# A change to a kernel

A Trainium2 kernel in Tile. Each change is traced through the code before it is run; then its result is given, and at the end why.

## The inputs

From the reference program:

~~~python
D_MODEL = 2048
BATCH = 1
SEQ = 128
DEPTH = 2
DEC_BATCH = 1
DEC_SEQ = 512
PAST_LEN = 256
GRID_W = 64
HEAD_DIM = 128
Q_BLOCK = 128
WINDOW = 128
ROPE_THETA = 10000.0
EPS = 1e-6
NEG_INF = -1e30
N_EVEN = (DEPTH + 1) // 2
N_ODD = DEPTH // 2
MIX_W = D_MODEL
HALF_W = MIX_W // 2
A_HEADS = HALF_W // HEAD_DIM
A_KV = A_HEADS // 4
A_GROUP = A_HEADS // A_KV
A_W = A_HEADS * HEAD_DIM
A_KV_W = A_KV * HEAD_DIM
B_W = HALF_W
C_HEADS = HALF_W // (2 * HEAD_DIM)
C_V_DIM = 2 * HEAD_DIM
C_QK_W = 2 * C_HEADS * HEAD_DIM
C_W = C_HEADS * C_V_DIM
D_HEADS = HALF_W // HEAD_DIM
D_KV = D_HEADS // 4
D_GROUP = D_HEADS // D_KV
D_W = D_HEADS * HEAD_DIM
D_KV_W = D_KV * HEAD_DIM
EVEN_SPLIT = (A_W, A_KV_W, A_KV_W, A_W, B_W, B_W, B_W, B_W)
ODD_SPLIT = (C_QK_W, C_QK_W, C_W, C_W, D_W, D_KV_W, D_KV_W, D_W)
EVEN_IN = sum(EVEN_SPLIT)
ODD_IN = sum(ODD_SPLIT)
kernel_name = 'hybrid_diffusion_prefix_trunk_step'
~~~

The reference program's inputs, by name, type and shape:

~~~text
x_prompt: float32 [1, 128, 2048]
x_sample: float32 [1, 512, 2048]
cache_a_k: float32 [1, 1, 2, 256, 128]
cache_a_v: float32 [1, 1, 2, 256, 128]
cache_c_k: float32 [1, 1, 2, 4, 256, 128]
cache_c_v: float32 [1, 1, 4, 256, 256]
cache_d_k: float32 [1, 1, 2, 256, 128]
cache_d_v: float32 [1, 1, 2, 256, 128]
c: float32 [1, 2048]
c_ctx: float32 [2048]
norm_g: float32 [2, 2048]
ada_w: float32 [2, 2048, 6144]
ada_b: float32 [2, 6144]
ev_w_in: float32 [1, 2048, 6656]
ev_w_out: float32 [1, 2048, 2048]
a_q_norm: float32 [1, 128]
a_k_norm: float32 [1, 128]
a_sink: float32 [1, 8]
b_conv: float32 [1, 3, 1024]
od_w_in: float32 [1, 2048, 6656]
od_w_out: float32 [1, 2048, 2048]
c_q_norm: float32 [1, 128]
c_k_norm: float32 [1, 128]
c_lambda: float32 [1, 4, 128]
c_out_norm: float32 [1, 256]
d_q_norm: float32 [1, 128]
d_k_norm: float32 [1, 128]
~~~

## The kernel

This version passes the check below. Parts that the changes do not touch are left out, as marked.

~~~python
import math
from contextlib import ExitStack
import ml_dtypes
import numpy as np
import concourse.bass as bass
import concourse.tile as tile
from concourse import mybir
from concourse._compat import with_exitstack
F32 = mybir.dt.float32
F32R = mybir.dt.float32r
BF16 = mybir.dt.bfloat16
AF = mybir.ActivationFunctionType
# ... lines 13 to 16 left out
P = 128
D = 2048
KT = D // P
NS = 512
NP = 128
NT = NS + NP
HALF = NT // 2
# ... lines 24 to 31 left out
OD = {n: o for n, o in zip(("cq", "ck", "cv", "cg", "dq", "dk", "dv", "dg"),
                           (0, 1024, 2048, 3072, 4096, 5120, 5376, 5632))}
P_BUFS = 4
W_BUFS = 4
TRANS = [0, 3, 4, 5]
GRACE = 3
RAW_AHEAD = 5
SPLIT_AHEAD = 3
# ... lines 40 to 46 stand in the diff
    V, A, PE, G = nc.vector, nc.scalar, nc.tensor, nc.gpsimd
    const = ctx.enter_context(tc.tile_pool(name="const", bufs=1))
    hpool = ctx.enter_context(tc.tile_pool(name="h", bufs=1))
    wpool = ctx.enter_context(tc.tile_pool(name="w", bufs=W_BUFS))
    small = ctx.enter_context(tc.tile_pool(name="small", bufs=4))
    dram = ctx.enter_context(tc.tile_pool(name="scratch", bufs=1, space=DRAM))
    pproj = ctx.enter_context(tc.tile_pool(name="pproj", bufs=1, space=PSUM))
    pS = ctx.enter_context(tc.tile_pool(name="pS", bufs=1, space=PSUM))
    pT = ctx.enter_context(tc.tile_pool(name="pT", bufs=2, space=PSUM))
    def psT():
        return pT.tile([P, 512], F32, tag="T", name="T")
    def load_rows(dst, name):
        nc.sync.dma_start(dst, I[name][0].partition_broadcast(P))
    pools = {}
    def open_pool(name):
        pools[name] = tc.tile_pool(name=name, bufs=1, reuse_waits="tile")
        pools["cur"] = pools[name].__enter__()
    def close(name):
        pools.pop(name).__exit__(None, None, None)
# ... lines 66 to 68 left out
    sT = const.tile([P, KT, 32], F32, name="sT")
# ... lines 70 to 73 left out
    rows_a = wpool.tile([P, P], F32, tag="raw", name="rows_a")
    def x_load(b):
        src = I["x_sample"][0, b * P:(b + 1) * P, :] if b < 4 else I["x_prompt"][0]
        ts = []
        for g in range(2):
            ts.append(hpool.tile([P, 1024], F32, tag=f"h{15 - 2 * b - g}", name="xb"))
# ... lines 80 to 87 left out
    rows_b = wpool.tile([P, P], F32, tag="raw", name="rows_b")
# ... lines 89 to 96 left out
    th = wpool.tile([32, P], F32, tag="raw", name="th")
    A.activation(th, rows_a[0:32, :], AF.Tanh, scale=0.5)
    V.scalar_tensor_tensor(out=rows_a[0:32, :], in0=th, scalar=1.0, in1=rows_a[0:32, :],
                           op0=ALU.add, op1=ALU.mult)
# ... lines 101 to 129 left out
    def ada_on_pe(l, cb, h=0, n=4, spare=()):
        acc, m, wd = psT(), 2 if spare else 32 // n, n * P
        order, ws = list(range(KT)), []
# ... lines 133 to 159 left out
    def ada_on_dve(blocks, tags, parts=1, tie=lambda: None):
        wt, wd = tags[2:5], 512 // parts
        bufs = 3 if wt[0] == wt[1] else 1
        for l, cb in blocks:
# ... lines 164 to 196 left out
            ready.add((l, cb))
            yield
    ready = set()
    def need(l, n, fill):
        while (l, 8 + n // 4) not in ready:
            next(fill)
    def split(hi, lo, x):
        A.activation(hi, x, AF.Copy)
        V.tensor_sub(lo, x, hi)
    hs = {}
    def new_h(k):
# ... lines 208 to 216 stand in the diff
    def split_w(raw):
        wh = wpool.tile(raw.shape, F32R, tag="wh", name="wh")
        wl = wpool.tile(raw.shape, F32R, tag="wl", name="wl")
        split(wh, wl, raw)
        mark[0] = wl[:, 0, 0:1]
        return wh, wl
    HV = ((0, slice(0, HALF)), (1, slice(HALF, NT)))
    def proj_q(pp, part, qd, pos, halves=HV, alone=False, js=(0, 4)):
        wh, wl = part
        for half_i, sl in halves:
            ps = pp[half_i][:, 0:HALF]
            for j in range(*js):
                hi, lo = hs[qd * 4 + j]
                i = j - js[0]
                PE.matmul(ps, wh[:, i, :], hi[:, sl], start=(j == js[0] if alone else (pos == 0 and j == 0)), stop=False)
                PE.matmul(ps, wh[:, i, :], lo[:, sl], start=False, stop=False)
                PE.matmul(ps, wl[:, i, :], hi[:, sl], start=False, stop=(j == js[1] - 1 if alone else (pos == 3 and j == 3)))
    def new_pp(i):
        if i == 2:
            t = pS.tile([P, 1024], F32, tag="S", name="Sp")
            return t[:, 0:512], t[:, 512:1024]
        return tuple(pproj.tile([P, 512], F32, tag=f"p{h}{i}", name=f"p{h}") for h in "ab")
    prep, attn = [], []
    def advance(queue, n):
        for g in queue[:n]:
            if next(g, DONE) is DONE:
                queue.remove(g)
    def drain(queue):
        while queue:
            advance(queue, 1)
    credit, pace = [0.0], [0.0]
    def slot(fill=None, rate=0.0, steps=1.0):
        advance(prep, len(prep))
        pace[0] += steps
        while pace[0] >= 1.0:
            advance(attn, 1)
            pace[0] -= 1.0
        credit[0] += rate
        while credit[0] >= 1.0:
            next(fill, None)
            credit[0] -= 1.0
    def run_tiles(jobs, w_ap, make_h, fill=None, rate=0.0, ahead=None, order=(0, 1, 2, 3), before=None,
                  last=None, by_half=False, trans=[], grace=0, cut=None, summed=None, led=None, fill_from=0, lead_in=None, steps=lambda i: 1.0):
        if trans:
            lp = tc.tile_pool(name="lead", bufs=1, side="right")
            lead_pool = lp.__enter__()
            sums = {n: lead_pool.tile([P, NT], F32, name=f"sum{n}") for n in trans}
            held = [n for n in range(2 + len(trans)) if n not in trans]
            leads = [n for m in range(len(held) + 1) for n in trans[m:m + 1] + held[m:m + 1]]
            leads += trans[len(held) + 1:]
        else:
            leads, held, lp = list(range(min(3, len(jobs)) if make_h else 0)), [], None
        lead = len(leads)
        pps = {n: (sums[n][:, 0:HALF], sums[n][:, HALF:NT]) if n in trans
# ... lines 271 to 277 stand in the diff
            for hv in [HV[:1], HV[1:]] if by_half and pos == 0 else [HV]:
                for k in range(4 * qd + js[0], 4 * qd + js[1]):
                    make_h(k, hv) if by_half else make_h(k)
                for n in leads:
# ... lines 282 to 288 stand in the diff
                        for i, sl in HV:
                            if ui == 0:
                                A.copy(pps[n][i], pp[i][:, 0:HALF])
                            else:
                                V.tensor_add(pps[n][i], pps[n][i], pp[i][:, 0:HALF])
                        if summed:
                            summed(ui, n, pps[n])
                    else:
                        proj_q(pps[n], parts[n], qd, pos, hv, js=js)
                    advance(attn, 1)
        if led:
            led()
        quarters = [(col, qd) for col, _ in jobs[lead:] for qd in range(4)]
        raws, parts = {}, {}
        def run_ahead(t):
            for i in range(len(raws), min(t + RAW_AHEAD, len(quarters))):
                raws[i] = load_raw(w_ap, *quarters[i])
                j = len(parts)
                if j < t + SPLIT_AHEAD and j <= i:
                    parts[j] = split_w(raws[j])
            for j in range(len(parts), min(t + SPLIT_AHEAD, len(quarters))):
                parts[j] = split_w(raws[j])
        def begin(fn, pp):
            g = fn(pp)
            if g is not None:
                prep.append(g)
                advance(prep, 1)
        def settle():
            while pending:
                n = pending.pop(0)
                drain(prep)
# ... lines 320 to 322 left out
            drain(prep)
        pending = list(range(lead))
        if lead == len(jobs):
            def go_on():
# ... lines 327 to 339 left out
        for i in range(lead, len(jobs)):
# ... lines 341 to 362 left out
            drain(prep)
# ... lines 364 to 369 left out
    def run_pairs(cols, w_ap, mov, room, begin, part, done, tail):
# ... lines 371 to 411 left out
        ops, parts = {}, {}
        q1, z, u2, u4 = room
# ... lines 414 to 452 left out
        for i, (p, name) in enumerate(seq):
            ps, rows_ = pproj.tile([P, 512], F32, tag=f"p{'ab'[i % 2]}{i // 2 % 2}", name="pq")[:, 0:HALF], mov[MOV[name]]
            for h in range(2):
                wh, wl = parts[2 * i + h]
                for j in range(4):
                    hi, lo = rows_(4 * h + j)
# ... lines 459 to 477 left out
        s = ap.tile([P, NT], F32, tag="stg", name="stg", bufs=2)
        for i, sl in HV:
            A.copy(s[:, sl], pp[i][:, 0:HALF])
        return s
    def to_rows(src, sample):
        t = psT()
        for i, b in enumerate(range(4) if sample else (4,)):
# ... lines 485 to 488 left out
    def gate(ap, pp, dst):
        t = ap.tile([P, NT], F32, tag="stg", name="gt_t", bufs=2)
        for i, sl in HV:
            A.activation(t[:, sl], pp[i][:, 0:HALF], AF.Tanh, scale=0.5)
            V.scalar_tensor_tensor(out=dst[:, sl], in0=t[:, sl], scalar=1.0, in1=pp[i][:, 0:HALF],
                                   op0=ALU.add, op1=ALU.mult)
    def k_gen(ap, pp, tag, src, gain, new_out):
        raw = ap.tile([P, 2, P], F32, tag="ctxk", name="ctxk", bufs=1)
        nc.sync.dma_start(raw, src.rearrange("(c p) d -> p c d", p=P))
        x = stage(ap, pp)
# ... lines 499 to 505 stand in the diff
                A.activation(junk, t[:, i * P:(i + 1) * P], AF.Square, accum_out=ss[:, b:b + 1])
            if sample:
                V.tensor_mul(kg[:, 0:4, :], t.rearrange("p (b f) -> p b f", b=4),
# ... lines 509 to 511 left out
        r = small.tile([P, 5], F32, tag="r", name="r")
        V.tensor_scalar(ss, ss, 1.0 / P, EPS, ALU.mult, ALU.add)
# ... lines 514 to 516 left out
        m1 = ap.tile([P, 4, P], F32, tag="rp", name="m1", bufs=3)
        m2 = ap.tile([P, 4, P], F32, tag="rp", name="m2", bufs=3)
# ... lines 519 to 522 left out
        V.scalar_tensor_tensor(out=z[:, :, 0, :], in0=x[:, :, 1, :], scalar=-1.0, in1=sinR,
                               op0=ALU.mult, op1=ALU.mult)
# ... lines 525 to 528 left out
        drain(attn)
        hi, lo = (ap.tile([P, 896], F32R, tag=tag + t, name=tag + t) for t in "hl")
        st[tag] = (hi, lo)
# ... lines 532 to 539 left out
    def q_gen(ap, pp, tag, gain, then=None, wait=True):
        x = ap.tile([P, NT], F32, tag="stg", name="qx", bufs=2)
        sq = ap.tile([P, NT], F32, tag="stg", name="qsq", bufs=2)
        for i, sl in HV:
            A.activation(x[:, sl], pp[i][:, 0:HALF], AF.Copy, scale=gain)
            A.activation(sq[:, sl], pp[i][:, 0:HALF], AF.Square)
        sw = ap.tile([P, NS], F32, tag="rp", name="qsw", bufs=3)
# ... lines 547 to 549 left out
        m = ap.tile([P, NS], F32, tag="rp", name="qm", bufs=3)
# ... lines 551 to 554 left out
        for g, o in enumerate((0, 256, 384)):
            PE.matmul(ss[32 * g:32 * g + 32, 0:256], ones, sq[:, o:o + 256], start=True, stop=True,
                      tile_position=(0, 32 * g))
        sb = ap.tile([96, 256], F32, tag="qs", name="qs", bufs=1)
        A.copy(sb, ss[0:96, 0:256])
        if wait:
            yield
        t = psT()
        for j in range(2):
            PE.transpose(t[:, j * 96:(j + 1) * 96], sb[:, j * P:(j + 1) * P], ident[0:96, 0:96])
# ... lines 565 to 575 stand in the diff
        if then:
            attn.append(then())
    def ctx_v(ap, src, hi, lo, w):
        raw = ap.tile([P, 2, w], F32, tag="ctxv", name="ctxv", bufs=1)
        nc.sync.dma_start(raw, src.rearrange("(c p) d -> p c d", p=P))
        split(hi[:, 0:2, :], lo[:, 0:2, :], raw)
    def v_gen(ap, pp, src, new_out, w=P, j=0, then=None):
        x = stage(ap, pp)
        yield
        if j == 0:
            drain(attn)
            st["v"] = tuple(ap.tile([P, 7, w], F32R, tag=t, name=t) for t in ("vh", "vl"))
            ctx_v(ap, src, *st["v"], w)
        hi, lo = st["v"]
        cols = slice(j * P, (j + 1) * P)
# ... lines 591 to 599 left out
    def soft(ap, width, s, n, rsc, nsink=None, sink=None):
        nm = small.tile([P, 1], F32, tag="nm", name="nm")
        V.tensor_reduce(nm, s, axis=AX.X, op=ALU.max, negate=True)
# ... lines 603 to 606 left out
        p = ap.tile([P, width], F32, tag="P", name="p", bufs=P_BUFS)
# ... lines 608 to 616 left out
    def pt_group(ap, pieces):
# ... lines 618 to 621 left out
        hi = ap.tile([P, 512], F32R, tag="pth", name="pth", bufs=2)
        lo = ap.tile([P, 512], F32R, tag="ptl", name="ptl", bufs=2)
        split(hi[:, 0:n], lo[:, 0:n], t[:, 0:n])
        return hi, lo
    def scores(q, blk, k, segs, masks=()):
        s = pS.tile([P, 1024], F32, tag="S", name="S")
        bs = slice(blk * P, (blk + 1) * P)
        for dst, k0, n in segs:
            ms = [(m, o) for m, o in masks if dst <= o < dst + n]
            d, ks = s[:, dst:dst + n], slice(k0, k0 + n)
            PE.matmul(d, q[0][:, bs], k[0][:, ks], start=True, stop=False)
            PE.matmul(d, q[0][:, bs], k[1][:, ks], start=False, stop=False)
            PE.matmul(d, q[1][:, bs], k[0][:, ks], start=False, stop=not ms)
            for i, (m, o) in enumerate(ms):
                PE.matmul(s[:, o:o + P], identb, m, start=False, stop=(i == len(ms) - 1))
        return s
    PROMPT_SEGS = [(0, CTX + NS - P, 2 * P)]
    DENSE_SEGS = [(128, 0, 384), (512, 384, 384)]
    def blk_plan(blk, banded):
        if blk == 4:
            return PROMPT_SEGS, (), P, 2 * P, [6]
        if not banded:
            return DENSE_SEGS, (), 128, 896, [0, 1, 2, 3, 4, 5]
        lo_b, hi_b = max(0, blk - 1), min(3, blk + 1)
        nb = (hi_b - lo_b + 1) * P
        masks = []
        if blk > 0:
            masks.append((mask_lo, 512))
        if blk < 3:
# ... lines 651 to 659 stand in the diff
            last = len(plan(u)[4])
            for c0 in cs:
                if c0 < last:
                    pts[u, c0] = pt_group(ap, [p[:, c * P:(c + 1) * P] for c in range(c0, min(c0 + 2, last))
                                               for p in ps[u]])
        def weigh(u, cs):
            chunks = plan(u)[4]
            if u not in os:
                os[u] = psT()[:, 0:256]
            for c0 in cs:
                for i in range(c0, min(c0 + 2, len(chunks))):
                    c, js, pt = chunks[i], slice((i - c0) * 256, (i - c0) * 256 + 256), pts[u, c0]
                    PE.matmul(os[u], v[0][:, c, :], pt[0][:, js], start=(i == 0), stop=False)
                    PE.matmul(os[u], v[0][:, c, :], pt[1][:, js], start=False, stop=False)
                    PE.matmul(os[u], v[1][:, c, :], pt[0][:, js], start=False, stop=(i == len(chunks) - 1))
            if max(cs) + 2 >= len(chunks):
# ... lines 676 to 682 stand in the diff
            ps.setdefault(u, []).append(p)
        for u in range(6):
            if u >= 2 and len(plan(u - 2)[4]) > 4:
                weigh(u - 2, [4])
            if u < 5:
                score(u, 0)
            if u >= 1:
                groups(u - 1, [0, 2])
            yield
            if u < 5:
                score(u, 1)
            if u >= 1:
                weigh(u - 1, [0, 2])
                groups(u - 1, [4])
            if u < 5:
                yield
        done()
# ... lines 700 to 709 left out
    gains = {n: vec[:, 154 + i:155 + i] for i, n in enumerate(("a_q_norm", "c_q_norm", "d_q_norm"))}
    gains.update({n: gain_rows[:, i, :] for i, n in enumerate(("a_k_norm", "c_k_norm", "d_k_norm"))})
# ... lines 712 to 715 left out
    fill0 = ada_on_dve(ada_rest[:N_FILL0], ("acc0", "acc1", "adaw", "adaw", "adaw", "z"))
    fill1 = ada_on_dve(ada_rest[N_FILL0:], ("acc0", "acc1", "adaw", "adaw", "adaw", "adaw"), 2,
                       lambda: mark[-1])
    ydram = [dram.tile([P, NT], F32, name=f"yd{k}") for k in range(KT)]
# ... lines 720 to 726 stand in the diff
    def y_maker(tags, width, held=()):
        def make(k):
            if k in held:
                drain(attn)
                t = y[k]
            else:
                t = pools["cur"].tile([P, width], F32, tag=tags[k % len(tags)], name="yin", bufs=4 // len(tags))[:, 0:NT]
                nc.sync.dma_start(t, ydram[k])
            hi, lo = new_h(k)
            split(hi, lo, t)
# ... lines 737 to 741 left out
    def x_block(b, ts):
        s4 = small.tile([P, 2], F32, tag="s4", name="s4")
        for g in range(4):
# ... lines 745 to 750 left out
            if g % 2 == 0:
                junk = pS.tile([P, 1024], F32, tag="S", name="sqj")
                A.activation(junk, ts[g // 2], AF.Square, accum_out=s4[:, g // 2:g // 2 + 1])
        ss = small.tile([P, 1], F32, tag="nm", name="ssx")
        V.tensor_reduce(ss, s4, axis=AX.X, op=ALU.add)
# ... lines 756 to 776 left out
    def h0_maker(k):
        x = xT[k // 4][:, k % 4, :]
        t = h_t[k % 2]
        for sl, c in TOKS:
            V.scalar_tensor_tensor(out=t[:, sl], in0=x[:, sl], scalar=gsc[0][:, k, c:c + 1], in1=rows[:, sl],
                                   op0=ALU.mult, op1=ALU.mult)
        hi, lo = new_h(k)
        for sl, c in TOKS:
            A.activation(hi[:, sl], t[:, sl], AF.Identity, bias=mod[0][:, k, c:c + 1])
            V.scalar_tensor_tensor(out=lo[:, sl], in0=t[:, sl], scalar=mod[0][:, k, c:c + 1], in1=hi[:, sl],
                                   op0=ALU.add, op1=ALU.subtract)
        if k == KT - 1:
            nc.sync.dma_start(tables, I["k_tables"])
            V.tensor_scalar(nsink, sink, -1.0, None, ALU.mult)
    def keep(ui, n, pp):
        g = {(4, 0): 0, (4, 4): 1, (5, 0): 2, (5, 4): 3}.get((ui, n))
        if g is not None:
# ... lines 794 to 798 left out
    def k_job(tag, src, gain, new_out):
        return lambda pp: k_gen(pools["cur"], pp, tag, src, gains[gain], new_out)
    def v_job(src, new_out, *a):
        return lambda pp: v_gen(pools["cur"], pp, src, new_out, *a)
# ... lines 803 to 809 stand in the diff
    def gate_job(i):
        def f(pp):
            if i - i % 2 not in gated:
                gated[i - i % 2] = y_pair(i - i % 2)
            gate(pools["cur"], pp, y[i])
# ... lines 815 to 825 stand in the diff
                    A.copy(d, o)
            def done():
# ... lines 828 to 834 stand in the diff
            ap = pools["cur"]
            if i < 8 and not load:
                drain(attn)
            if load and i % 2 == 0:
                y_pair(i)
                for k in (i, i + 1):
                    nc.sync.dma_start(y[k], ydram[k])
            t = ap.tile([P, NT], F32, tag="stg", name="gt_t", bufs=2)
            g = ap.tile([P, NT], F32, tag="rp", name="gg", bufs=3)
            for j, sl in HV:
                A.activation(t[:, sl], pp[j][:, 0:HALF], AF.Tanh, scale=0.5)
                V.scalar_tensor_tensor(out=g[:, sl], in0=t[:, sl], scalar=1.0, in1=pp[j][:, 0:HALF],
                                       op0=ALU.add, op1=ALU.mult)
            V.tensor_mul(y[i], y[i], g)
            save_y(i)
        return f
# ... lines 851 to 853 left out
        def f(pp):
            ap = pools["cur"]
            z = ap.tile([P, 644], F32, tag="z", name="z", bufs=1)
            for c in (0, 513, 514, 643):
                V.memset(z[:, c:c + 1], 0.0)
            u = st["u"]
            V.tensor_mul(z[:, 1:1 + HALF], pp[0][:, 0:HALF], u[:, 0:HALF])
            V.tensor_mul(z[:, 1 + HALF:1 + NS], pp[1][:, 0:NS - HALF], u[:, HALF:NS])
            V.tensor_mul(z[:, 515:643], pp[1][:, NS - HALF:HALF], u[:, SPLIT])
            t = ap.tile([P, 642], F32, tag="rp", name="cv", bufs=3)
            V.tensor_scalar(t, z[:, 0:642], conv_w[:, 0, i:i + 1], None, ALU.mult)
            for j in (1, 2):
                V.scalar_tensor_tensor(out=t, in0=z[:, j:j + 642], scalar=conv_w[:, j, i:i + 1], in1=t,
                                       op0=ALU.mult, op1=ALU.add)
            st["cv"] = t
        return f
    def b_job(i):
        def f(pp):
            if i % 2 == 0:
                y_pair(8 + i)
            t, d = st["cv"], y[8 + i]
            V.tensor_mul(d[:, 0:HALF], pp[0][:, 0:HALF], t[:, 0:HALF])
            V.tensor_mul(d[:, HALF:NS], pp[1][:, 0:NS - HALF], t[:, HALF:NS])
            V.tensor_mul(d[:, SPLIT], pp[1][:, NS - HALF:HALF], t[:, 514:642])
        return f
    jobs = []
# ... lines 880 to 882 left out
    for i in range(4):
        kv, h = i // 2, 2 * i
# ... lines 885 to 896 left out
    run_tiles(jobs, I["ev_w_in"][0], h0_maker, fill0, FILL0, ada_group, trans=TRANS, grace=GRACE, cut=((0, 2), (2, 4)),
              summed=keep, led=even_start, lead_in=lambda: ada_on_pe(0, 0, 0, 2))
    drain(prep)
    for _ in fill0:
# ... lines 901 to 903 left out
    W_OUT = [I["ev_w_out"][0], I["od_w_out"][0]]
    T, t1 = [], []
    def big(tag, shape=(P, NT), dtype=F32, bufs=1):
        n = 6 * HALF if tag[0] == "T" else 8 * P
        return pools["cur"].tile([P, n], dtype, tag=tag, name=tag, bufs=bufs)
# ... lines 909 to 935 left out
    def res_load(l, n):
        st["xr", n] = pools["cur"].tile([P, NT], F32, tag="xr", name="xr", bufs=3)
        nc.sync.dma_start(st["xr", n], xdram[n] if l else x0dram[n // 4][:, n % 4 * NT:(n % 4 + 1) * NT])
    def res_sum(l, n, src, cs):
        xr = st["xr", n]
        for i, dsl, ssl, c in cs:
            V.scalar_tensor_tensor(out=xr[:, dsl], in0=src[:, ssl], scalar=hgt[l][:, n, c:c + 1],
                                   in1=xr[:, dsl], op0=ALU.mult, op1=ALU.add)
    def late_yin(k):
        t = pools["cur"].tile([P, NT], F32, tag="xr", name="yin", bufs=3)
        nc.sync.dma_start(t, ydram[k])
        split(*new_h(k), t)
    def half_of(k0, i):
        sl = HV[i][1]
        return lambda j: (hs[k0 + j][0][:, sl], hs[k0 + j][1][:, sl])
# ... lines 951 to 957 stand in the diff
            while len(raws) < min(t + 4, len(quarters)):
                raws.append(load_raw(w, *quarters[len(raws)]))
            while len(parts) < min(t + SPLIT_AHEAD, len(quarters)):
                parts.append(split_w(raws[len(parts)]))
        run_ahead(0)
        go_on()
        for n in range(3, n0):
            pp, t = new_pp((n - 3) % 2), 4 * (n - 3)
            for hv in ([HV] if n < n0 - 1 else [HV[1:], HV[:1]]):
                for qd in range(4):
                    proj_q(pp, parts[t + qd], qd, qd, hv)
                    run_ahead(min(t + qd + 1, len(quarters) - 3))
                    advance(attn, 1 if len(hv) == 2 else 2)
                    go_on()
                if len(hv) == 1 and hv[0][0]:
                    drain(attn)
                    for j in range(8):
                        hi, lo = hs[j]
                        split(hi[:, HALF:NT], lo[:, HALF:NT], t1[j])
            while n == n0 - 1 and go_on():
                pass
            drain(prep)
            g = job(n)(pp)
            if g is not None:
                prep.append(g)
                advance(prep, 1)
        run_pairs([(cols[n], cols[n + 1]) for n in range(n0, len(cols), 2)], w,
# ... lines 985 to 991 stand in the diff
                res_load(l, n)
                for i in range(2):
                    res_sum(l, n, pp[i], CS[:1] if i == 0 else CS[1:])
                yield
                finish(n)
            return f
        def later(n):
            yield
            finish(n)
        def begin(p):
            for t in range(2):
                res_load(l, n0 + 2 * p + t)
        def part(p, t, h, src):
            res_sum(l, n0 + 2 * p + t, src, CS[1:] if h else CS[:1])
        seen = set()
        def done(p, t, h, src):
            n = n0 + 2 * p + t
            part(p, t, h, src)
            if n >= KT - 2:
                last(t, h)
# ... lines 1012 to 1018 stand in the diff
            return make_y0(k)
        if k == 8:
            close("even")
            open_pool("mid")
            st["acc"] = pools["cur"].tile([P, NT], F32, name="acc")
            st["sq"] = pools["cur"].tile([P, NT], F32, name="sq")
            attn.append(forms(ydram))
        late_yin(k)
    def squares(n, sl=slice(0, NT)):
        if n == 0:
            A.activation(st["acc"], st["xr", n], AF.Square)
        else:
            A.activation(st["sq"][:, sl], st["xr", n][:, sl], AF.Square)
# ... lines 1032 to 1035 left out
    def x1_last(t, h):
        n, sl = KT - 2 + t, HV[h][1]
# ... lines 1038 to 1042 left out
        if h:
            drain(prep)
    def norm_half(n, h):
        sl = HV[h][1]
# ... lines 1047 to 1076 left out
    def h1_maker(k, hv):
# ... lines 1078 to 1090 left out
        hi, lo = hs[k]
        toks = TOKS if len(hv) == 2 else (((0, slice(0, HALF), 0, 0),), CS[1:])[hv[0][0]]
        toks = [(x[-3], x[-1]) if len(x) == 4 else x for x in toks]
        for sl, c in toks:
# ... lines 1095 to 1097 left out
        sl = slice(toks[0][0].start, toks[-1][0].stop)
# ... lines 1099 to 1101 left out
    def odd_start():
        ap = pools["cur"]
        lam4 = ap.tile([P, 4, P], F32, tag="rp", name="lam4", bufs=3)
        nc.sync.dma_start(lam4, I["c_lambda"][0].rearrange("a d -> (a d)").partition_broadcast(P)
                          .rearrange("p (a d) -> p a d", a=4))
        lp = ap.tile([P, 2, P], F32, tag="rp", name="lp", bufs=3)
        V.tensor_mul(lp, lam4[:, 0:4:2, :], lam4[:, 1:4:2, :])
        ls = small.tile([P, 2], F32, tag="ls", name="ls", bufs=1)
        V.tensor_reduce(ls, lp, axis=AX.X, op=ALU.add)
        le = small.tile([P, 2], F32, tag="le", name="le", bufs=1)
        A.activation(le, ls, AF.Exp)
        V.tensor_sub(nlam, le[:, 1:2], le[:, 0:1])
        V.tensor_scalar(nlam, nlam, -LAM_INIT, None, ALU.add)
        con = ap.tile([P, 2 * P], F32, name="con")
        st["con"] = con
        nc.sync.dma_start(con, I["c_out_norm"][0].partition_broadcast(P))
# ... lines 1118 to 1135 stand in the diff
            pp, rr, ll = zip(*maps)
            maps.clear()
            w = small.tile([P, 1], F32, tag="w", name="w")
            V.scalar_tensor_tensor(out=w, in0=ll[0], scalar=nlam, in1=rr[1], op0=ALU.mult, op1=ALU.mult)
            V.scalar_tensor_tensor(out=pp[0][:, 0:n], in0=pp[1][:, 0:n], scalar=w, in1=pp[0][:, 0:n],
                                   op0=ALU.mult, op1=ALU.add)
# ... lines 1142 to 1146 left out
        def weigh(u):
            chunks = blk_plan(u, False)[4]
            last = len(chunks) - 1
            o = psT()[:, 0:256]
            for i, c in enumerate(chunks):
                ph, pl = (x[:, (i % 4) * P:(i % 4) * P + P] for x in pts[u][i // 4])
                PE.matmul(o, ph, v[0][:, c, :], start=(i == 0), stop=False)
                PE.matmul(o, ph, v[1][:, c, :], start=False, stop=False)
                PE.matmul(o, pl, v[0][:, c, :], start=False, stop=(i == last))
# ... lines 1156 to 1162 stand in the diff
            G.tensor_tensor(rn, ssq, half[:, 0:1], op=ALU.pow)
            V.scalar_tensor_tensor(out=on, in0=on, scalar=rn, in1=st["con"], op0=ALU.mult, op1=ALU.mult)
            ons[u] = on
        def out(u):
            x = psT()
            for j in range(2):
                PE.transpose(x[:, j * P:(j + 1) * P], ons[u][:, j * P:(j + 1) * P], ident)
            d, x = t[:, :, u * P:(u + 1) * P], x[:, 0:256].rearrange("p (j q) -> p j q", j=2)
            if gt is None:
                A.copy(d, x)
            else:
                V.tensor_mul(d, x, d)
        for u in range(7):
            if u >= 2:
                out(u - 2)
            if u < 5:
                score(u, 0)
            if 1 <= u < 6:
                groups(u - 1)
            if u < 6:
                yield
            if u < 5:
                score(u, 1)
            if 1 <= u < 6:
                weigh(u - 1)
# ... lines 1188 to 1195 stand in the diff
        return lambda t, sl, src: (
            A.activation(st[t][:, sl], src, AF.Tanh, scale=0.5),
            V.scalar_tensor_tensor(out=g[:, sl], in0=st[t][:, sl], scalar=1.0, in1=src, op0=ALU.add, op1=ALU.mult),
            nc.gpsimd.dma_start(gdram[FRONT[n]], g) if (n in half_done) else half_done.add(n))
    half_done, outs = set(), {}
    def front_job(n):
        def f(pp):
            put = gate_out(n)
            for i, sl in HV:
                put(("sq", "acc")[i], sl, pp[i][:, 0:HALF])
# ... lines 1206 to 1209 left out
    def front_done(p, t, h, src):
        outs[t](("sq", "acc")[t], HV[h][1], src)
    def front_tail(name):
        if name == "P6":
            for g in range(3):
                t, ks = big("w8", bufs=4), range(3 * g, min(3 * g + 3, 8))
                for i, k in enumerate(ks):
                    nc.sync.dma_start(t[:, i * HALF:(i + 1) * HALF], hdram[k][:, HALF:NT])
                for i, k in enumerate(ks):
                    hi, lo = hs[k]
                    split(hi[:, HALF:NT], lo[:, HALF:NT], t[:, i * HALF:(i + 1) * HALF])
    project(I["od_w_in"][0], [(OD["cg"] + i * P) if i < 8 else OD["dg"] + (i - 8) * P for i in FRONT], N_FRONT, h1_maker,
            front_job, front_begin, None, front_done, front_tail, by_half=True)
    nc.sync.dma_start(tables, I["k_tables"])
    close("mid")
    open_pool("odd")
    odd_start()
    def gates_back(i):
        if i not in FRONT:
            return None
        t = y_pair(i)
# ... lines 1231 to 1265 stand in the diff
            close("odd")
            open_pool("fin")
            attn.append(forms(ydram))
        if k % 8 >= 4:
            late_yin(k)
        else:
            t = pools["cur"].tile([P, 768], F32, tag="P", name="yin", bufs=P_BUFS)[:, 0:NT]
            nc.sync.dma_start(t, ydram[k])
            split(*new_h(k), t)
    def rows_out(n):
        xr = st["xr", n]
        ot = pools["cur"].tile([P, 5, P], F32, tag="ot", name="ot", bufs=2)
        A.copy(ot[:, 0:4, :], to_rows(cols_of(xr), True).rearrange("p (b f) -> p b f", b=4))
        A.copy(ot[:, 4, :], to_rows(cols_of(xr), False))
        nc.gpsimd.dma_start(O["y_sample"][0, :, n * P:(n + 1) * P].rearrange("(b p) d -> p b d", p=P), ot[:, 0:4, :])
        nc.gpsimd.dma_start(O["y_prompt"][0, :, n * P:(n + 1) * P], ot[:, 4, :])
    def rows_later(n):
        yield
        rows_out(n)
    def rows_last(t, h):
        n = KT - 2 + t
        if t:
            if h == 0:
                prep.append(rows_later(n))
            return
        if h == 0:
            st["ot"] = pools["cur"].tile([P, 5, P], F32, tag="ot", name="ot", bufs=2)
        xr, ot, tr, bs = st["xr", n], st["ot"], psT(), (2, 3, 4) if h else (0, 1)
        for i, b in enumerate(bs):
            PE.transpose(tr[:, i * P:(i + 1) * P], xr[:, b * P:(b + 1) * P], ident)
        A.copy(ot[:, bs[0]:bs[0] + 2, :], tr[:, 0:2 * P].rearrange("p (b f) -> p b f", b=2))
        nc.sync.dma_start(O["y_sample"][0, bs[0] * P:(bs[0] + 2) * P, n * P:(n + 1) * P]
                          .rearrange("(b p) d -> p b d", p=P), ot[:, bs[0]:bs[0] + 2, :])
# ... lines 1299 to 1305 stand in the diff
        "b_conv", "od_w_in", "od_w_out", "c_q_norm", "c_k_norm", "c_lambda", "c_out_norm", "d_q_norm", "d_k_norm"]
_OUTS = {"y_prompt": (1, 128, 2048), "y_sample": (1, 512, 2048),
         "new_a_k": (1, 1, 2, 128, 128), "new_a_v": (1, 1, 2, 128, 128),
         "new_c_k": (1, 1, 2, 4, 128, 128), "new_c_v": (1, 1, 4, 128, 256),
         "new_d_k": (1, 1, 2, 128, 128), "new_d_v": (1, 1, 2, 128, 128)}
def _shape_constants():
# ... lines 1312 to 1316 left out
    def cols(a, sign):
# ... lines 1318 to 1320 left out
    tables = np.concatenate([rows(np.cos(ang)), rows(np.sin(ang)), cols(np.cos(ang), 1), cols(np.sin(ang), -1)], axis=1)
    band = np.stack([np.where(j < i, -1e30, 0.0), np.where(j > i, -1e30, 0.0), np.eye(P)], axis=1)
    return {"k_ident": np.eye(P, dtype=np.float32), "k_tables": np.ascontiguousarray(tables),
            "k_band": np.ascontiguousarray(band.astype(ml_dtypes.bfloat16))}
# ... lines 1325 to 1331 stand in the diff
    for name, a in data.items():
        arrays[f"in_{name}"] = a
        I[name] = nc.dram_tensor(f"in_{name}", a.shape, mybir.dt.from_np(a.dtype), kind="ExternalInput").ap()
    for name, shape in _OUTS.items():
        O[name] = nc.dram_tensor(f"out_{name}", shape, F32, kind="ExternalOutput").ap()
    with tile.TileContext(nc) as tc:
        trunk_kernel(tc, I, O)
    r = _run(nc, [arrays], core_ids=[0])
    return tuple(r.results[0][f"out_{name}"] for name in _OUTS)
~~~

## The check

Each version is built for the chip and then run in the instruction-level simulator with its race detector on. The run must end, and the outputs must be finite and agree with the reference within bounds. A version can fail by a data race, a semaphore race, a deadlock, NaN or inf, wrong values, a read of memory that it has not written, or a refusal by the build. The simulator fills memory that was never written with NaN and refuses most reads of bytes that still belong to an earlier tile. Tile gives a tile its slot at its first write; tiles of one tag take their slots in the order in which the code first writes them, while other ready work may be reordered; a deadlock over slots is found when the kernel is built. The race detector takes semaphore waits and drains, with what follows from them, as order. Queue order serves between TensorE's matmuls and transposes, except in the row-tile case below; on another engine it does not order a compute instruction's write after an earlier compute instruction's read, whatever the distance. It also counts as data races, when nothing orders them, two engines on one PSUM bank and 32-partition quadrant, reads included; two matmuls from different row tiles of one tiling mode into one bank and quadrant; and two Pool instructions in which different Q7 cores both read or both write the same 16 partitions, the cores being counted from each operand's start partition. A wait on an engine's compute instruction covers its earlier compute instructions. Most reads of SBUF or PSUM bytes last written under another tensor's name are refused, padding included.

## Change 1, to the kernel above

~~~diff
--- before.py
+++ after.py
@@ -40,7 +40,7 @@
 N_FILL0 = 12
 FILL0 = 1.2
 FILL1 = 1.0
-FILL1_FROM = 4
+FILL1_FROM = 16
 @with_exitstack
 def trunk_kernel(ctx: ExitStack, tc: tile.TileContext, I: dict, O: dict):
     nc = tc.nc
@@ -208,9 +208,9 @@
         t = hpool.tile([P, 2, NT], F32R, tag=f"h{k}", name=f"h{k}")
         hs[k] = t[:, 0, :], t[:, 1, :]
         return hs[k]
-    def load_raw(w_ap, col, qd, js=(0, 4)):
+    def load_raw(w_ap, col, qd, js=(0, 4), queue=None):
         raw = wpool.tile([P, js[1] - js[0], P], F32, tag="raw", name="raw")
-        nc.sync.dma_start(raw, w_ap[(qd * 4 + js[0]) * P:(qd * 4 + js[1]) * P, col:col + P]
+        (queue or nc.sync).dma_start(raw, w_ap[(qd * 4 + js[0]) * P:(qd * 4 + js[1]) * P, col:col + P]
                           .rearrange("(k p) n -> p k n", p=P))
         return raw
     mark = [None]
@@ -271,7 +271,8 @@
                else new_pp(1 + held.index(n) if trans else n) for n in leads}
         units = [(pos, qd, js) for pos, qd in enumerate(order) for js in (cut if cut and pos in (0, 3) else [(0, 4)])]
         for ui, (pos, qd, js) in enumerate(units if leads else ()):
-            raws = {n: load_raw(w_ap, jobs[n][0], qd, js) for n in leads[:W_BUFS]}
+            queue = nc.gpsimd if trans and ui else None
+            raws = {n: load_raw(w_ap, jobs[n][0], qd, js, queue) for n in leads[:W_BUFS]}
             if ui == 0 and lead_in:
                 lead_in()
             parts = {n: split_w(raws[n]) for n in raws}
@@ -282,7 +283,7 @@
                     if ahead and n == leads[1] and ui + 1 < len(units):
                         ahead(*units[ui + 1][1:])
                     if n not in parts:
-                        parts[n] = split_w(load_raw(w_ap, jobs[n][0], qd, js))
+                        parts[n] = split_w(load_raw(w_ap, jobs[n][0], qd, js, nc.gpsimd if trans else None))
                     if n in trans:
                         pp = new_pp(0)
                         proj_q(pp, parts[n], qd, pos, alone=True, js=js)
@@ -499,7 +500,7 @@
         yield
         ss = small.tile([P, 5], F32, tag="ss", name="ss")
         kg = ap.tile([P, 5, P], F32, tag="rp", name="kg", bufs=3)
-        junk = ap.tile([P, P], F32, tag="junk", name="junk", bufs=1)
+        junk = ap.tile([P, P * st["sets"]], F32, tag="junk", name="junk", bufs=1)[:, 0:P]
         for sample in (True, False):
             t = to_rows(cols_of(x), sample)
             for i, b in enumerate(range(4) if sample else (4,)):
@@ -565,11 +566,12 @@
         u = small.tile([P, 6], F32, tag="ss", name="u")
         V.tensor_scalar(u.rearrange("p (j g) -> p j g", j=2),
                         t[:, 0:192].rearrange("p (j g x) -> p j g x", j=2, g=3)[:, :, :, 0], P * EPS, None, ALU.add)
-        drain(attn)
-        r6 = small.tile([P, 6], F32, tag="r" + tag, name="r" + tag, bufs=1)
+        while len(attn) >= st["sets"]:
+            advance(attn, 1)
+        r6 = small.tile([P, 6], F32, tag="r" + tag, name="r" + tag, bufs=2)
         G.tensor_tensor(r6, u, half[:, 0:6], op=ALU.pow)
         r = [r6[:, c:c + 1] for c in (0, 3, 1, 4, 5)]
-        hi, lo = (ap.tile([P, NT], F32R, tag=tag + t, name=tag + t) for t in "hl")
+        hi, lo = (ap.tile([P, NT], F32R, tag=tag + t, name=tag + t, bufs=st["sets"]) for t in "hl")
         split(hi[:, 0:NS], lo[:, 0:NS], m)
         split(hi[:, SPLIT], lo[:, SPLIT], x[:, SPLIT])
         st[tag] = (hi, lo, r)
@@ -651,9 +653,9 @@
             masks.append((mask_hi, 512 + (blk + 1 - lo_b) * P))
         return ([(256, 0, CTX), (512, CTX + lo_b * P, nb)], masks, 256, 512 + nb,
                 [0, 1] + [2 + b for b in range(lo_b, hi_b + 1)])
-    def pair_gen(ap, width, k, banded, emit, done, sinks):
-        v = st["v"]
+    def pair_gen(ap, width, k, v, qs, banded, begin, emit, done, sinks):
         ps, pts, os = {}, {}, {}
+        begin()
         def plan(u):
             return blk_plan(u, banded)
         def groups(u, cs):
@@ -676,7 +678,7 @@
                 emit(u, os.pop(u))
         def score(u, j):
             segs, masks, lo, hi, _ = plan(u)
-            q = st[f"q{j}"]
+            q = qs[j]
             s = scores(q, u, k, segs, masks)
             p, rl, _ = soft(ap, width, s[:, lo:hi], hi - lo, q[2][u], *sinks[j])
             V.tensor_scalar(p[:, 0:hi - lo], p[:, 0:hi - lo], rl, None, ALU.mult)
@@ -720,7 +722,7 @@
     x0dram = [dram.tile([P, 4 * NT + 1], F32, name=f"x0d{g}") for g in range(4)]
     xdram, hdram, gdram = ([dram.tile([P, NT], F32, name=f"{n}{k}") for k in range(KT)] for n in ("xd", "hd", "gd"))
     y = [None] * KT
-    st = {}
+    st = {"sets": 1}
     def save_y(*ks):
         for k in ks:
             nc.gpsimd.dma_start(ydram[k], y[k])
@@ -803,7 +805,7 @@
     def q_job(tag, gain, then=None):
         return lambda pp: q_gen(pools["cur"], pp, tag, gains[gain], then)
     def y_pair(i):
-        t = pools["cur"].tile([P, 2, NT], F32, tag="y", name="y", bufs=2)
+        t = pools["cur"].tile([P, 2, NT], F32, tag="y", name="y", bufs=3 - st["sets"])
         y[i], y[i + 1] = t[:, 0, :], t[:, 1, :]
         return t
     gated = {}
@@ -815,11 +817,13 @@
         return f
     def pair_then(width, kk, i, banded, gated):
         def then():
-            if not banded:
-                gated[i] = gates_back(i)
-            t = gated[i] if i in gated else y_pair(i)
+            t = []
+            def begin():
+                if not banded:
+                    gated[i] = gates_back(i)
+                t.append(gated[i] if i in gated else y_pair(i))
             def emit(blk, o):
-                d, o = t[:, :, blk * P:(blk + 1) * P], o.rearrange("p (j q) -> p j q", j=2)
+                d, o = t[0][:, :, blk * P:(blk + 1) * P], o.rearrange("p (j q) -> p j q", j=2)
                 if i in gated:
                     V.tensor_mul(d, o, d)
                 else:
@@ -828,7 +832,7 @@
                 if i in gated:
                     save_y(i, i + 1)
             sinks = [(nsink[:, j:j + 1], sink[:, j:j + 1]) if banded else () for j in (i, i + 1)]
-            return pair_gen(pools["cur"], width, st[kk], banded, emit, done, sinks)
+            return pair_gen(pools["cur"], width, st[kk], st["v"], (st["q0"], st["q1"]), banded, begin, emit, done, sinks)
         return then
     def late_gate_job(i, load=False):
         def f(pp):
@@ -951,7 +955,7 @@
     def form_of(i):
         return lambda j: (T[j][:, 0, i * HALF:(i + 1) * HALF], T[j][:, 1, i * HALF:(i + 1) * HALF])
     def project(w, cols, n0, maker, job, begin, part, done, tail, **kw):
-        go_on = run_tiles([(cols[n], job(n)) for n in range(3)], w, maker, order=(0, 2, 1, 3), **kw)
+        go_on = run_tiles([(cols[n], job(n)) for n in range(3)], w, maker, **{"order": (0, 2, 1, 3), **kw})
         quarters = [(cols[n], qd) for n in range(3, n0) for qd in range(4)]
         raws, parts = [], []
         def run_ahead(t):
@@ -985,7 +989,7 @@
                   {"B11": half_of(0, 0), "T1": half_of(0, 1), "B21": half_of(8, 0), "B22": half_of(8, 1),
                    "T2": form_of(0), "T3": form_of(1), "T4": form_of(2)}, room, begin, part, done, tail)
         drain(prep)
-    def project_out(l, maker, finish, last, tail):
+    def project_out(l, maker, finish, last, tail, **kw):
         n0 = N_SINGLE[l]
         def job(n):
             def f(pp):
@@ -1012,7 +1016,7 @@
             elif n in seen:
                 prep.append(later(n))
             seen.add(n)
-        project(W_OUT[l], [n * P for n in range(KT)], n0, maker, job, begin, part, done, tail)
+        project(W_OUT[l], [n * P for n in range(KT)], n0, maker, job, begin, part, done, tail, **kw)
     make_y0 = y_maker(("q0h", "q0l", "q1h", "q1l"), NT)
     def y0_maker(k):
         if k < 4:
@@ -1118,18 +1122,18 @@
         V.tensor_scalar(con, con, 1.0 - LAM_INIT, None, ALU.mult)
     def diff_then(h):
         def then():
-            return diff_gen(pools["cur"], h, gates_back(2 * h))
+            return diff_gen(pools["cur"], h, st["v"], [(st[f"k{m}"], st[f"q{m}"]) for m in range(2)])
         return then
-    def diff_gen(ap, h, gt):
-        v = st["v"]
+    def diff_gen(ap, h, v, kq):
+        gt = gates_back(2 * h)
         t = y_pair(2 * h) if gt is None else gt
         ps, pts, ons, rls = {}, {}, {}, {}
         maps = []
         def score(u, m):
             segs, masks, lo, hi, _ = blk_plan(u, False)
             n = hi - lo
-            q = st[f"q{m}"]
-            s = scores(q, u, st[f"k{m}"], segs)
+            k, q = kq[m]
+            s = scores(q, u, k, segs)
             maps.append(soft(ap, 768, s[:, lo:hi], n, q[2][u]))
             if m == 0:
                 return
@@ -1156,7 +1160,7 @@
             on = ap.tile([P, 256], F32, tag="on", name="on", bufs=2)
             V.tensor_scalar(on, o, rls[u], None, ALU.mult)
             ssq = small.tile([P, 1], F32, tag="ssq", name="ssq")
-            junk = ap.tile([P, 256], F32, tag="junk2", name="junk2")
+            junk = ap.tile([P, 256], F32, tag="junk", name="junk")
             A.activation(junk, on, AF.Square, accum_out=ssq)
             V.tensor_scalar(ssq, ssq, 1.0 / 256, EPS, ALU.mult, ALU.add)
             rn = small.tile([P, 1], F32, tag="rn", name="rn")
@@ -1188,8 +1192,7 @@
             if u < 6:
                 yield
         save_y(2 * h, 2 * h + 1)
-    heads = (3, 0, 1, 2)
-    FRONT = [i for i in range(KT) if i // 2 != heads[0]]
+    FRONT = [i for i in range(KT) if i not in (4, 5)]
     N_FRONT = 6
     def gate_out(n):
         g = pools["cur"].tile([P, NT], F32, tag="xr", name="g", bufs=3)
@@ -1231,35 +1234,49 @@
         for j in range(2):
             nc.sync.dma_start(t[:, j, :], gdram[i + j])
         return t
+    def very_late_gate(i):
+        def f(pp):
+            ap = pools["cur"]
+            ti, t, g = (ap.tile([P, NT], F32, tag=tag, name=n, bufs=b)
+                        for tag, n, b in (("rp", "yg", 3), ("stg", "gt_t", 2), ("rp", "gg", 3)))
+            nc.sync.dma_start(ti, ydram[i])
+            for j, sl in HV:
+                A.activation(t[:, sl], pp[j][:, 0:HALF], AF.Tanh, scale=0.5)
+                V.scalar_tensor_tensor(out=g[:, sl], in0=t[:, sl], scalar=1.0, in1=pp[j][:, 0:HALF],
+                                       op0=ALU.add, op1=ALU.mult)
+            V.tensor_mul(g, ti, g)
+            nc.gpsimd.dma_start(ydram[i], g)
+        return f
     gated.clear()
+    st["sets"] = 2
     jobs = []
-    for n, h in enumerate(heads):
+    for n in range(4):
+        kv, h = n // 2, 2 * n
+        then = pair_then(768, f"k{kv}", 8 + h, False, gated)
+        jobs.append((OD["dq"] + h * P, q_job("q0", "d_q_norm")))
+        jobs.append((OD["dq"] + (h + 1) * P, q_job("q1", "d_q_norm", then if n % 2 else None)))
+        if n % 2 == 0:
+            jobs.append((OD["dk"] + kv * P, k_job(f"k{kv}", I["cache_d_k"][0, 0, kv], "d_k_norm", O["new_d_k"][0, 0, kv])))
+            jobs.append((OD["dv"] + kv * P, v_job(I["cache_d_v"][0, 0, kv], O["new_d_v"][0, 0, kv], P, 0, then)))
+    for h in range(4):
+        for m in range(2):
+            jobs.append((OD["cq"] + (m * 4 + h) * P, q_job(f"q{m}", "c_q_norm")))
         for m in range(2):
             jobs.append((OD["ck"] + (m * 4 + h) * P,
                          k_job(f"k{m}", I["cache_c_k"][0, 0, m, h], "c_k_norm", O["new_c_k"][0, 0, m, h])))
-            jobs.append((OD["cq"] + (m * 4 + h) * P, q_job(f"q{m}", "c_q_norm")))
         for j in range(2):
             jobs.append((OD["cv"] + h * 256 + j * P,
                          v_job(I["cache_c_v"][0, 0, h], O["new_c_v"][0, 0, h][:, j * P:(j + 1) * P], 256, j,
                                diff_then(h) if j else None)))
-    brisk = set()
-    for n in range(4):
-        kv, h = n // 2, 2 * n
-        if n % 2 == 0:
-            jobs.append((OD["dk"] + kv * P, k_job(f"k{kv}", I["cache_d_k"][0, 0, kv], "d_k_norm", O["new_d_k"][0, 0, kv])))
-            jobs.append((OD["dv"] + kv * P, v_job(I["cache_d_v"][0, 0, kv], O["new_d_v"][0, 0, kv])))
-        jobs.append((OD["dq"] + h * P, q_job("q0", "d_q_norm")))
-        jobs.append((OD["dq"] + (h + 1) * P, q_job("q1", "d_q_norm", pair_then(768, f"k{kv}", 8 + h, False, gated))))
-        if n % 2 == 0:
-            brisk |= {len(jobs), len(jobs) + 1}
-    for j in range(2):
-        jobs.append((OD["cg"] + heads[0] * 256 + j * P, late_gate_job(2 * heads[0] + j, True)))
+    brisk = {len(jobs), len(jobs) + 1}
+    for i in (4, 5):
+        jobs.append((OD["cg"] + i * P, very_late_gate(i)))
     run_tiles(jobs, I["od_w_in"][0], None, fill1, FILL1, fill_from=FILL1_FROM,
               steps=lambda i: 1.5 if i in brisk else 1.0)
     drain(prep)
-    advance(attn, 1)
+    drain(attn)
     def y1_maker(k):
-        if k == 4:
+        if k == 12:
             for _ in fill1:
                 pass
             drain(attn)
@@ -1299,7 +1316,7 @@
         if h:
             V.tensor_copy(ot[:, 4, :], tr[:, 2 * P:3 * P])
             nc.scalar.dma_start(O["y_prompt"][0, :, n * P:(n + 1) * P], ot[:, 4, :])
-    project_out(1, y1_maker, rows_out, rows_last, lambda name: None)
+    project_out(1, y1_maker, rows_out, rows_last, lambda name: None, order=(0, 2, 3, 1))
     close("fin")
 _INS = ["x_prompt", "x_sample", "cache_a_k", "cache_a_v", "cache_c_k", "cache_c_v", "cache_d_k", "cache_d_v",
         "c", "c_ctx", "norm_g", "ada_w", "ada_b", "ev_w_in", "ev_w_out", "a_q_norm", "a_k_norm", "a_sink",
@@ -1325,7 +1342,7 @@
 def kernel(**inputs):
     import concourse.bacc as _bacc
     from concourse.bass_utils import run_bass_kernel_spmd as _run
-    nc = _bacc.Bacc("TRN2", target_bir_lowering=False, num_devices=1, dynamic_dma_scratch_size=8192)
+    nc = _bacc.Bacc("TRN2", target_bir_lowering=False, num_devices=1, dynamic_dma_scratch_size=4096)
     arrays, I, O = {}, {}, {}
     data = {n: np.ascontiguousarray(inputs[n]) for n in _INS}
     data.update(_shape_constants())
~~~

### Trace

1. Hunks in order.
 - FILL1_FROM 4→16: when `fill1` starts.
 - `load_raw` gains `queue`; `trans` units after the first load tag `raw` (4 slots) through gpsimd.
 - k_gen's `junk` becomes `P * st["sets"]` wide, sliced to P.
 - q_gen: a bounded advance replaces `drain(attn)`; `r`+tag gets 2 bufs; q hi/lo get `st["sets"]` bufs.
 - pair_gen takes `v`, `qs`, `begin`; `y` bufs are `3 - st["sets"]`.
 - project and project_out pass `order`.
 - diff_gen takes `v`, `kq`; `junk2` becomes `junk`.
 - FRONT excludes 4, 5 instead of 6, 7; very_late_gate is added; D jobs come before C jobs.
 - y1_maker swaps pools at k == 12 under order (0, 2, 3, 1).
 - DMA scratch goes 8192→4096.

2. FILL1_FROM. The jobs number 12 (D) + 24 (C) + 2 = 38, that is 152 quarters, so 16 lies inside. Whatever is left of the generator is run by `for _ in fill1: pass` in y1_maker before `close("odd")`. Its tiles therefore end inside their pool. Closed.

3. Gpsimd weight loads. Could the Pool queue block for ever on a `raw` slot? Unit ui loads `leads[:W_BUFS]`, four tiles, and each slot's previous reader is a `split_w` written earlier in the code. The wait therefore points backward. `ui == 0` stays on sync. The source and destination are both F32, so there is no cast, and gpsimd is legal for DRAM to SBUF. One load is 128 × 4 runs of 512 bytes, 512 runs; rows_out already sends 4 × 128 = 512 runs by `nc.gpsimd.dma_start`. With 4096 bytes of scratch per partition and 16-byte descriptors there is room for 256 per partition over 16 partitions, as the Trainium skill describes the rings. Nothing printed exceeds that.

4. q slots. Is a q tile overwritten while an attention generator still reads it? With sets = 2, trace tag `q0h`.
 - n=0 takes slot 0; v_gen appends its attention: attn=[n0].
 - n=1: length 1 < 2, slot 1; q1 appends: [n0, n1].
 - q0 of n=2: were the length still 2, `advance(attn, 1)` would run until n0 leaves; slot 0 is then free in code order.
 - k_gen of n=2 drains everything.
 - n=3: attn=[n2], slot 1, then [n2, n3]. C h=0: n2 is finished, slot 0.
 - h=1: k_gen of h=0 drained n3, so slot 1 is free. h=3: h=1 ended at h=2's k drain.
 `rq0` and `rq1` with two slots follow the same cycle. With sets = 1 the loop equals a drain. Every release precedes its reuse in the code, so no cycle arises.

5. Captured state. Does an attention started late read a later q, k or v? `pair_gen(..., st[kk], st["v"], (st["q0"], st["q1"]), ...)` evaluates its arguments when `then()` runs. For even n that is in v_gen, after q0, q1, k and v; for odd n it is in q1, when `k{kv}` and `v` of the same kv stand. v_gen's append is in the left-out lines 591 to 599, but the old C jobs already gave it `diff_then(h)`. `k0`, `vh` and `vl` are single-slot; k_gen prints `drain(attn)` before its new tile, and v_gen drains at j == 0. diff_gen takes `kq` the same way at j=1. No stale binding remains.

6. The `y` slot, one in the odd layer. Generators run one at a time, since `advance(attn, 1)` touches only `queue[:1]`. `begin()` is in pair_gen's body, and `gates_back` in diff_gen's, so each runs at the first `next`. The earlier pair has by then executed `done()` or `save_y(2 * h, 2 * h + 1)`. The sync DMA into the new `y` waits for a gpsimd DMA already in the code; weights behind it on SP wait, but that save does not depend on them. In the even layer bufs stay 2, and `late_gate_job` drains attn before touching `y[i]` for i < 8, so the deferred y_pair has run. Lines 885 to 896 (even job order) are left out.

7. One tag `junk` for k_gen and diff_gen. Suspicion: could diff's junk be first written between two uses of k_gen's, so that the slot frees only on a later instruction? Generators switch only at a yield or an advance. From `junk = ap.tile(...)` to the end of the loop the printed lines hold neither. The three hidden lines, 509 to 511, begin with the completion of the open `V.tensor_mul(kg[:, 0:4, :], ...` call, leaving two for the prompt branch; they are not printed. diff's junk is written and never read. Both are [P, 256] in the odd layer, and the 128-column slice matches the activation's input. On the printed lines this holds.

8. Shapes under a tag. `vh` now starts as [P, 7, 128] and grows to 256 wide in C. Slots take the largest tile of a tag, and `raw` already begins with the smaller `rows_a`. C's two j jobs write both column halves before diff reads.

9. PSUM. q_gen's `t` is read by the `V.tensor_scalar(u, ...)` before attn advances. An open `os[u]` holds one of two `T` banks while others use the second, with each psT tile consumed before a yield in the printed code. No new bank user appears.

10. Gates. FRONT has 14 entries, 0 to 3 and 6 to 15; 14 − 6 = 8 gives four pairs in run_pairs. `gates_back(4)` returns None, so h=2 writes plain output into `y_pair(4)` and saves ydram[4], ydram[5]. h=3's k_gen drains h=2, so that save precedes `nc.sync.dma_start(ti, ydram[i])`. The product is gate × value as in the old late gate; each half uses its own `sl`, and the write-back is a full [P, 640]. ti and g take two of three `rp` slots, t one of two `stg`. GpSimd only issues a DMA; the PSUM read is by ACT and DVE. Heads 6, 7 and D pairs read gdram entries that front_job or front_done filled.

11. End of the layer. `drain(attn)` saves ydram[6], ydram[7] before y1_maker. Order (0, 2, 3, 1) makes k = 0–3, 8–11, 12–15, 4–7. The swap at k == 12 falls on the third unit; k = 0–3 and 8–11 use tag `P` in "odd", the other eight have k % 8 ≥ 4 and use late_yin in "fin". forms(ydram) finds all 16 rows written. proj_q's start and stop go by `pos`, so the permutation leaves the accumulation groups whole. `{"order": (0, 2, 1, 3), **kw}` raises no duplicate argument.

12. Space in "odd": q tiles +4 × 2560 = 10240; y −5120; junk +512; junk2 −1024; together +4608. r tiles add two small slots, about 64 bytes. Scratch returns 4096. Net growth is about 576 bytes. The total cannot be formed, since pool contents are partly left out; growth is small. The even layer gains room.

13. Weighing. No certain fault was found. The riskiest new access is the ydram[4], ydram[5] read in very_late_gate, closed by k_gen's `drain(attn)` for h=3; the q double slot is closed by `while len(attn) >= st["sets"]`. What remains is the space margin and the unseen lines 509 to 511. The forecast is a pass.

Verdict before the run: it passes the check (chance of passing: 80 in 100).

### Result

The version passed the check. It also gave the right result on a Trainium2 chip.

## Why change 1 passed

A near version deadlocked:

~~~text
DeadlockException: Deadlock detected!
Tile S_24311 (needed by I-24312, InstMatmult from kernel.py::635) is waiting for a slot of tag 'S' (without tag= or offset=, a tile's tag is its name) of pool 'pS' (bufs=1); all of that tag's slots are held by Sp_24070.
Tile wh_24629 (needed by I-24631, InstActivation from kernel.py::204) is waiting for a slot of tag 'wh' (without tag= or offset=, a tile's tag is its name) of pool 'w' (bufs=3); all of that tag's slots are held by wh_24398, wh_24402, wh_24406.
[cut]
~~~

From that version to this one (the hunks that bear on the fault; 7 others are left out):

~~~diff
--- before.py
+++ after.py
@@ -48,5 +48,5 @@
     const = ctx.enter_context(tc.tile_pool(name="const", bufs=1))
     hpool = ctx.enter_context(tc.tile_pool(name="h", bufs=1))
-    wpool = ctx.enter_context(tc.tile_pool(name="w", bufs=3))
+    wpool = ctx.enter_context(tc.tile_pool(name="w", bufs=W_BUFS))
     small = ctx.enter_context(tc.tile_pool(name="small", bufs=4))
     dram = ctx.enter_context(tc.tile_pool(name="scratch", bufs=1, space=DRAM))
@@ -297,6 +297,5 @@
                     else:
                         proj_q(pps[n], parts[n], qd, pos, hv, js=js)
-                    for _ in range(lead_steps[pos]):
-                        advance(attn, 1)
+                    advance(attn, 1)
         if led:
             led()
@@ -1251,9 +1269,13 @@
                          v_job(I["cache_c_v"][0, 0, h], O["new_c_v"][0, 0, h][:, j * P:(j + 1) * P], 256, j,
                                diff_then(h) if j else None)))
-    run_tiles(jobs, I["od_w_in"][0], None, fill1, FILL1, fill_from=FILL1_FROM)
+    brisk = {len(jobs), len(jobs) + 1}
+    for i in (4, 5):
+        jobs.append((OD["cg"] + i * P, very_late_gate(i)))
+    run_tiles(jobs, I["od_w_in"][0], None, fill1, FILL1, fill_from=FILL1_FROM,
+              steps=lambda i: 1.5 if i in brisk else 1.0)
     drain(prep)
-    advance(attn, 1)
+    drain(attn)
     def y1_maker(k):
-        if k == 4:
+        if k == 12:
             for _ in fill1:
                 pass
@@ -1295,5 +1317,5 @@
             V.tensor_copy(ot[:, 4, :], tr[:, 2 * P:3 * P])
             nc.scalar.dma_start(O["y_prompt"][0, :, n * P:(n + 1) * P], ot[:, 4, :])
-    project_out(1, y1_maker, rows_out, rows_last, lambda name: None, order=(0, 2, 3, 1), lead_steps=(2, 1, 1, 1))
+    project_out(1, y1_maker, rows_out, rows_last, lambda name: None, order=(0, 2, 3, 1))
     close("fin")
 _INS = ["x_prompt", "x_sample", "cache_a_k", "cache_a_v", "cache_c_k", "cache_c_v", "cache_d_k", "cache_d_v",
~~~

The riskiest place is the hand-over from the odd layer to `project_out`. Its `run_tiles` leads call `new_pp(2)`, whose tile `Sp` takes the only slot of tag `S` at its first write. That tile stays open over all four positions, because the group closes at `pos == 3`. Every lead also runs `advance(attn, 1)`, and an attention step that reaches `scores` needs the same slot.

The change gives the odd layer two more jobs and ends it with `drain(attn)`, so the h=3 generator has made its last `S` tile before `Sp` is first written.

The near version had no `very_late_gate` jobs. Its last job queued the h=3 generator, and only `advance(attn, 1)` followed; `lead_steps=(2, 1, 1, 1)` meant to spread the rest over the leads. The message matches: `S_24311` waits while `Sp_24070` holds the slot. Freeing `Sp` takes projection matmuls that come later in the code, and their `wh_24629` waits for three held tiles. The link from those tiles back to `S_24311` is cut. `W_BUFS` is 4, but a fourth `wh` alone would likely only delay this (not run).

The deciding rule, first writes in code order within one slot, is Tile's; the message shows the slot held by `Sp_24070`.

The trace in hindsight. Step 11 quotes the drain, but only for data: "`drain(attn)` saves ydram[6], ydram[7] before y1_maker". That the h=3 generator has by then made its last `S` tile is nowhere said; step 9 traces the `T` banks only.

Step 3 is false: "`ui == 0` stays on sync". There are six leads, and `leads[:W_BUFS]` covers four; the other two load by `nc.gpsimd if trans else None`, with no test of `ui`. Step 1's "after the first" has the same slip.

Step 12 recounts: 10240 − 5120 + 512 − 1024 = 4608; plus 64, minus 4096, gives 576.

Steps 5, 6 and 7 touched left-out lines. The result settles the space margin and the shared `junk`.

To carry over. When a change moves leftover generator steps across a phase boundary, list the single-slot PSUM tags those steps still allocate, and check that the next phase does not hold one of them open while it advances the generator.
